# PSUM layout of the two-bank block products (FFN output, mLSTM projections and output projection), with the SBUF placement of their moving operands

A Trainium2 kernel in raw Bass, reviewed for correctness before it was run.

## The reference

~~~python
import jax, jax.numpy as jnp
from jax import lax
import numpy as np
D_MODEL = 1024
BATCH = 1
SEQ = 512
DEPTH = 2
DEC_BATCH = 1
DEC_SEQ = 64
PAST_LEN = 128
CHUNK = 64
N_MIXERS = 2
N_POOL_LAYERS = (DEPTH + 1) // N_MIXERS
N_MLSTM_LAYERS = DEPTH // N_MIXERS
POOL_WINDOWS = (2, 4, 8, 16)
POOL_GROUPS = len(POOL_WINDOWS)
POOL_GROUP_WIDTH = D_MODEL // POOL_GROUPS
POOL_HIST = max(POOL_WINDOWS) - 1
MLSTM_HEADS = 4
MLSTM_DQK = D_MODEL // (2 * MLSTM_HEADS)
MLSTM_DV = D_MODEL // MLSTM_HEADS
MLSTM_QK = MLSTM_HEADS * MLSTM_DQK
MLSTM_V = MLSTM_HEADS * MLSTM_DV
MLSTM_IN = 2 * MLSTM_QK + 2 * MLSTM_V + 2 * MLSTM_HEADS
D_FF = 2816
EPS = 1e-6
kernel_name = 'pool_mlstm_macaron_stream_step'
def _rmsnorm(x, g):
    x32 = x.astype(jnp.float32)
    y = x32 * lax.rsqrt(jnp.mean(x32 * x32, axis=-1, keepdims=True) + EPS) * g.astype(jnp.float32)
    return y.astype(x.dtype)
def _swiglu(u, w_in, w_out):
    h = u @ w_in
    a, b = h[..., :D_FF], h[..., D_FF:]
    return (jax.nn.silu(a) * b) @ w_out
def _pool_mixer(u, hist, pos0, w_pool, b_pool, scale):
    B, S, _ = u.shape
    ext = jnp.concatenate([hist.astype(u.dtype), u], axis=1)
    ext32 = ext.astype(jnp.float32)
    csum = jnp.pad(jnp.cumsum(ext32, axis=1), ((0, 0), (1, 0), (0, 0)))
    pos = pos0 + jnp.arange(S)
    hi = csum[:, POOL_HIST + 1:POOL_HIST + 1 + S]
    means = []
    for g, w in enumerate(POOL_WINDOWS):
        c = slice(g * POOL_GROUP_WIDTH, (g + 1) * POOL_GROUP_WIDTH)
        lo = csum[:, POOL_HIST + 1 - w:POOL_HIST + 1 - w + S, c]
        cnt = jnp.minimum(pos + 1, w).astype(jnp.float32)
        means.append((hi[..., c] - lo) / cnt[None, :, None])
    d = jnp.concatenate(means, axis=-1) - ext32[:, POOL_HIST:]
    d = d.reshape(B, S, POOL_GROUPS, POOL_GROUP_WIDTH)
    y = jnp.einsum('bsgc,gce->bsge', d, w_pool.astype(jnp.float32)).reshape(B, S, D_MODEL)
    y = (y + b_pool.astype(jnp.float32)) * scale.astype(jnp.float32)
    return y.astype(u.dtype), ext[:, -POOL_HIST:]
def _mlstm_cell(q, k, v, log_i, log_f, C0, n0, m0):
    B, S, H, _ = q.shape
    L = min(CHUNK, S)
    NC = S // L
    def blocks(a):
        a = a.reshape((B, NC, L, H) + a.shape[3:])
        return jnp.moveaxis(a, (1, 3), (0, 2))
    causal = jnp.tril(jnp.ones((L, L), dtype=bool))
    def step(carry, xs):
        C, n, m = carry
        qc, kc, vc, ic, fc = xs
        b = jnp.cumsum(fc, axis=-1)
        log_d = jnp.where(causal, b[..., :, None] - b[..., None, :] + ic[..., None, :], -jnp.inf)
        log_state = b + m[..., None]
        m_t = jnp.maximum(jnp.max(log_d, axis=-1), log_state)
        w_intra = jnp.exp(log_d - m_t[..., None])
        w_state = jnp.exp(log_state - m_t)
        s = jnp.einsum('bhtd,bhsd->bhts', qc, kc) * w_intra
        num = jnp.einsum('bhts,bhsv->bhtv', s, vc) + w_state[..., None] * jnp.einsum('bhvd,bhtd->bhtv', C, qc)
        den = jnp.sum(s, axis=-1) + w_state * jnp.einsum('bhd,bhtd->bht', n, qc)
        h = num / jnp.maximum(jnp.abs(den), jnp.exp(-m_t))[..., None]
        m_new = m_t[..., -1]
        w_carry = jnp.exp(b[..., -1] + m - m_new)
        w_write = jnp.exp(b[..., -1:] - b + ic - m_new[..., None])
        C_new = w_carry[..., None, None] * C + jnp.einsum('bhsv,bhsd->bhvd', vc * w_write[..., None], kc)
        n_new = w_carry[..., None] * n + jnp.einsum('bhs,bhsd->bhd', w_write, kc)
        return (C_new, n_new, m_new), h
    init = (C0.astype(jnp.float32), n0.astype(jnp.float32), m0.astype(jnp.float32))
    xs = (blocks(q), blocks(k), blocks(v), blocks(log_i), blocks(log_f))
    (C, n, m), h = lax.scan(step, init, xs)
    h = jnp.moveaxis(h, (0, 2), (1, 3)).reshape(B, S, H, MLSTM_DV)
    return h, (C, n, m)
def _mlstm_mixer(u, C0, n0, m0, w_in, b_i, b_f, g_norm, w_out):
    B, S, _ = u.shape
    p = u @ w_in
    o0 = 2 * MLSTM_QK + MLSTM_V
    g0 = o0 + MLSTM_V
    q = p[..., :MLSTM_QK].astype(jnp.float32).reshape(B, S, MLSTM_HEADS, MLSTM_DQK) * (MLSTM_DQK ** -0.5)
    k = p[..., MLSTM_QK:2 * MLSTM_QK].astype(jnp.float32).reshape(B, S, MLSTM_HEADS, MLSTM_DQK)
    v = p[..., 2 * MLSTM_QK:o0].astype(jnp.float32).reshape(B, S, MLSTM_HEADS, MLSTM_DV)
    o = p[..., o0:g0].astype(jnp.float32)
    log_i = p[..., g0:g0 + MLSTM_HEADS].astype(jnp.float32) + b_i.astype(jnp.float32)
    log_f = jax.nn.log_sigmoid(p[..., g0 + MLSTM_HEADS:].astype(jnp.float32) + b_f.astype(jnp.float32))
    h, state = _mlstm_cell(q, k, v, log_i, log_f, C0, n0, m0)
    h = h * lax.rsqrt(jnp.mean(h * h, axis=-1, keepdims=True) + EPS)
    h = h.reshape(B, S, MLSTM_V) * g_norm.astype(jnp.float32)
    y = (jax.nn.sigmoid(o) * h).astype(u.dtype) @ w_out
    return y, state
def _trunk(x, pool_hist, mC, mn, mm, pos0, norm_ffn1, ffn1_w_in, ffn1_w_out, norm_mix, pool_w, pool_b,
           pool_scale, mlstm_w_in, mlstm_b_i, mlstm_b_f, mlstm_norm, mlstm_w_out, norm_ffn2, ffn2_w_in,
           ffn2_w_out, norm_final):
    pool_new, C_new, n_new, m_new = [], [], [], []
    for i in range(DEPTH):
        j = i // N_MIXERS
        x = x + 0.5 * _swiglu(_rmsnorm(x, norm_ffn1[i]), ffn1_w_in[i], ffn1_w_out[i])
        u = _rmsnorm(x, norm_mix[i])
        if i % N_MIXERS == 0:
            y, hist = _pool_mixer(u, pool_hist[j], pos0, pool_w[j], pool_b[j], pool_scale[j])
            pool_new.append(hist.astype(pool_hist.dtype))
        else:
            y, (C, n, m) = _mlstm_mixer(u, mC[j], mn[j], mm[j], mlstm_w_in[j], mlstm_b_i[j], mlstm_b_f[j],
                                        mlstm_norm[j], mlstm_w_out[j])
            C_new.append(C.astype(mC.dtype))
            n_new.append(n.astype(mn.dtype))
            m_new.append(m.astype(mm.dtype))
        x = x + y
        x = x + 0.5 * _swiglu(_rmsnorm(x, norm_ffn2[i]), ffn2_w_in[i], ffn2_w_out[i])
    return _rmsnorm(x, norm_final), jnp.stack(pool_new), jnp.stack(C_new), jnp.stack(n_new), jnp.stack(m_new)
def setup_inputs(seed: int = 0) -> dict:
    key = jax.random.key(seed)
    ks = jax.random.split(key, 24)
    f32 = jnp.float32
    def nrm(k, shape, scale):
        return jax.random.normal(k, shape, f32) * scale
    b_f = jnp.broadcast_to(jnp.linspace(3.0, 6.0, MLSTM_HEADS, dtype=f32), (N_MLSTM_LAYERS, MLSTM_HEADS))
    return {
        'x_prompt': nrm(ks[0], (BATCH, SEQ, D_MODEL), 1.0),
        'x_sample': nrm(ks[1], (DEC_BATCH, DEC_SEQ, D_MODEL), 1.0),
        'state_pool': nrm(ks[2], (N_POOL_LAYERS, DEC_BATCH, POOL_HIST, D_MODEL), 1.0),
        'state_mlstm_C': nrm(ks[3], (N_MLSTM_LAYERS, DEC_BATCH, MLSTM_HEADS, MLSTM_DV, MLSTM_DQK), 0.1),
        'state_mlstm_n': nrm(ks[4], (N_MLSTM_LAYERS, DEC_BATCH, MLSTM_HEADS, MLSTM_DQK), 0.1),
        'state_mlstm_m': nrm(ks[5], (N_MLSTM_LAYERS, DEC_BATCH, MLSTM_HEADS), 0.5),
        'norm_ffn1': 1.0 + nrm(ks[6], (DEPTH, D_MODEL), 0.05),
        'ffn1_w_in': nrm(ks[7], (DEPTH, D_MODEL, 2 * D_FF), D_MODEL ** -0.5),
        'ffn1_w_out': nrm(ks[8], (DEPTH, D_FF, D_MODEL), D_FF ** -0.5),
        'norm_mix': 1.0 + nrm(ks[9], (DEPTH, D_MODEL), 0.05),
        'pool_w': nrm(ks[10], (N_POOL_LAYERS, POOL_GROUPS, POOL_GROUP_WIDTH, POOL_GROUP_WIDTH), POOL_GROUP_WIDTH ** -0.5),
        'pool_b': nrm(ks[11], (N_POOL_LAYERS, D_MODEL), 0.02),
        'pool_scale': 1.0 + nrm(ks[12], (N_POOL_LAYERS, D_MODEL), 0.1),
        'mlstm_w_in': nrm(ks[13], (N_MLSTM_LAYERS, D_MODEL, MLSTM_IN), D_MODEL ** -0.5),
        'mlstm_b_i': nrm(ks[14], (N_MLSTM_LAYERS, MLSTM_HEADS), 0.1),
        'mlstm_b_f': b_f + nrm(ks[15], (N_MLSTM_LAYERS, MLSTM_HEADS), 0.1),
        'mlstm_norm': 1.0 + nrm(ks[16], (N_MLSTM_LAYERS, MLSTM_V), 0.05),
        'mlstm_w_out': nrm(ks[17], (N_MLSTM_LAYERS, MLSTM_V, D_MODEL), MLSTM_V ** -0.5),
        'norm_ffn2': 1.0 + nrm(ks[18], (DEPTH, D_MODEL), 0.05),
        'ffn2_w_in': nrm(ks[19], (DEPTH, D_MODEL, 2 * D_FF), D_MODEL ** -0.5),
        'ffn2_w_out': nrm(ks[20], (DEPTH, D_FF, D_MODEL), D_FF ** -0.5),
        'norm_final': 1.0 + nrm(ks[21], (D_MODEL,), 0.05),
    }
def reference(x_prompt, x_sample, state_pool, state_mlstm_C, state_mlstm_n, state_mlstm_m, norm_ffn1,
              ffn1_w_in, ffn1_w_out, norm_mix, pool_w, pool_b, pool_scale, mlstm_w_in, mlstm_b_i, mlstm_b_f,
              mlstm_norm, mlstm_w_out, norm_ffn2, ffn2_w_in, ffn2_w_out, norm_final):
    weights = (norm_ffn1, ffn1_w_in, ffn1_w_out, norm_mix, pool_w, pool_b, pool_scale, mlstm_w_in, mlstm_b_i,
               mlstm_b_f, mlstm_norm, mlstm_w_out, norm_ffn2, ffn2_w_in, ffn2_w_out, norm_final)
    B = x_prompt.shape[0]
    zero_pool = jnp.zeros((N_POOL_LAYERS, B, POOL_HIST, D_MODEL), state_pool.dtype)
    zero_C = jnp.zeros((N_MLSTM_LAYERS, B, MLSTM_HEADS, MLSTM_DV, MLSTM_DQK), state_mlstm_C.dtype)
    zero_n = jnp.zeros((N_MLSTM_LAYERS, B, MLSTM_HEADS, MLSTM_DQK), state_mlstm_n.dtype)
    zero_m = jnp.zeros((N_MLSTM_LAYERS, B, MLSTM_HEADS), state_mlstm_m.dtype)
    y_prompt, pool_p, C_p, n_p, m_p = _trunk(x_prompt, zero_pool, zero_C, zero_n, zero_m, 0, *weights)
    y_sample, pool_s, C_s, n_s, m_s = _trunk(x_sample, state_pool, state_mlstm_C, state_mlstm_n,
                                             state_mlstm_m, PAST_LEN, *weights)
    return (y_prompt, y_sample, pool_p, C_p, n_p, m_p, pool_s, C_s, n_s, m_s)
_drawn_inputs = setup_inputs
def setup_inputs(seed=0):
    import zlib
    import numpy as np
    out = dict(_drawn_inputs(seed))
    spreads = {}
    factors = {'state_mlstm_n': 8.0, 'state_mlstm_m': 8.0, 'mlstm_norm': 3.12}
    for name, (base, spread) in spreads.items():
        noise = np.random.default_rng([zlib.crc32(name.encode()), seed]).standard_normal(out[name].shape)
        drawn = base * np.exp(spread * noise) if base else spread * noise
        out[name] = __import__('jax').numpy.asarray(drawn.astype(out[name].dtype))
    for name, factor in factors.items():
        out[name] = (out[name] * factor).astype(out[name].dtype)
    return out
~~~

## The kernel before

This version passed the check below.

Parts that the change does not touch are left out, as marked.

~~~python
import concourse.bass as bass
from concourse import mybir
P = 128
D_MODEL = 1024
DT = D_MODEL // P
KP = DT // 2
SEQ, DEC_SEQ = 512, 64
TOK = SEQ + DEC_SEQ
HALF = TOK // 2
D_FF = 2816
FT = D_FF // P
PAIRS = FT // 2
HIST = 15
GROUPS = 4
U_STRIDE = (TOK + HIST + 15) // 16 * 16
IN, NEXT, START, LAST, BAND = 0, 128, 128 + HIST, 128 + 2 * HIST, 128 + 2 * HIST + DEC_SEQ
HEADS = 4
DV = 256
C_ROW = (HEADS * (DV + 1) * 4 + 31) // 32 * 32
CH = 128
NB = SEQ // CH + 1
EPS = 1e-6
N_PROJ = 3 * DT
ENTRY = 4 * P
RING = 8
OUT_UNIT = (6, 5)
PIECES = ("nB11", "T1", "nB21", "nB22", "nT3", "T2", "nT4")
MOVING = {"M1": "nB11", "M2": "nB21", "M3": "nB22", "M4": "nT4", "M5": "T1", "M6": "T2", "M7": "nT3"}
# ... lines 29 to 40 left out
COLD, WARM = product_orders()
def order_of(f, ph):
    return COLD if f < 2 and ph == 0 else WARM
ROOT_AT = (6, 6, 4, 5)
TURN_ROOT_AT = ((9, 10), (9, 10), (5, 6, 7, 8), (6, 7, 8, 9))
PARTS = ((0, 2), (2, 4), (4, 7))
# ... lines 47 to 99 left out
AT, KEYS, PLACE, LEAVES, RAW_AFTER, SLOT, TURN = unit_tables()
U_POOL, U_M, U_MOUT, U_END = AT["pool", 0], AT["gates",], AT["mout", 0], len(KEYS)
def encoder_step(nc, a):
    F32, F32R = mybir.dt.float32, mybir.dt.float32r
    ALU, ACT = mybir.AluOpType, mybir.ActivationFunctionType
# ... lines 105 to 110 left out
    def sb(name, shape, dt=F32, at=None):
        size = 4
        for s in shape[1:]:
            size *= s
        return nc.alloc_sbuf_tensor_at(name, shape, dt, offset=region(size) if at is None else at)
    x = sb("x", [P, DT, TOK])
    def align(size, residue=0):
        place[0] += (residue - place[0]) % size
    align(256)
    u_at = region(KP * 7 * 2 * HALF * 4)
    u7 = sb("u7", [P, KP, 7, 2, HALF], F32R, at=u_at)
    align(256, 128)
    up_at = u_at + KP * 2 * 7 * HALF * 4 - 2 * DT * U_STRIDE * 4
    up_hi = sb("up_hi", [P, DT, U_STRIDE], F32R, at=up_at)
    up_lo = sb("up_lo", [P, DT, U_STRIDE], F32R, at=up_at + DT * U_STRIDE * 4)
    um_at = u_at + KP * 2 * 7 * HALF * 4 - 2 * DT * TOK * 4
    um_hi = sb("um_hi", [P, DT, TOK], F32R, at=um_at)
    um_lo = sb("um_lo", [P, DT, TOK], F32R, at=um_at + DT * TOK * 4)
    raw_at = region(9 * ENTRY * 4)
    raw_a12_odd = sb("raw_a12_odd", [P, ENTRY])
    w_raw = sb("w_raw", [P, 2, 2 * ENTRY], at=raw_at)
    raw_a12 = [sb("raw_a12", [P, ENTRY], at=raw_at), raw_a12_odd]
    raw_a22 = sb("raw_a22", [P, ENTRY], at=raw_at + ENTRY * 4)
    raw_z = [sb(f"raw_z{s}", [P, ENTRY], at=raw_at + (2 + s) * ENTRY * 4) for s in range(2)]
    raw_y = [sb(f"raw_y{s}", [P, ENTRY], at=raw_at + (4 + 2 * s) * ENTRY * 4) for s in range(2)]
    raw_x = [sb(f"raw_x{s}", [P, ENTRY], at=raw_at + (5 + 2 * s) * ENTRY * 4) for s in range(2)]
    w_hi, w_lo = sb("w_hi", [P, RING * ENTRY], F32R), sb("w_lo", [P, RING * ENTRY], F32R)
    rstd = sb("rstd", [P, TOK])
    rows_at = region(4 * TOK * 4)
    tmp = sb("tmp", [P, 2, TOK], at=rows_at)
    sumsq, sq = sb("sumsq", [P, TOK], at=rows_at + 2 * TOK * 4), sb("sq", [P, TOK], at=rows_at + 3 * TOK * 4)
    side_at = region(7 * HALF * 4)
    side = sb("side", [P, 7, HALF], at=side_at)
    xt_at = region(TOK * 4)
    xt = sb("xt", [P, TOK], at=xt_at)
    s1_buf = [side[:, 0, :], xt[:, 0:HALF]]
    s5_buf = [side[:, 1 + s, :] for s in range(2)]
    s2_buf = [side[:, 3 + s, :] for s in range(2)]
    up_buf = [side[:, 5 + s, :] for s in range(2)]
    hall = region(2 * PAIRS * TOK * 4)
    hall_end = hall + 2 * PAIRS * TOK * 4
    h_hi = sb("h_hi", [P, PAIRS, TOK], F32R, at=hall)
    h_lo = sb("h_lo", [P, PAIRS, TOK], F32R, at=hall + PAIRS * TOK * 4)
    stages = [sb(f"stage{k}", [P, 7, HALF], at=hall + k * 7 * HALF * 4) for k in range(KP)]
    hist = sb("hist", [P, DT, HIST])
    gains, ngains = sb("gains", [P, 7, DT]), sb("ngains", [P, 7, DT])
    vecs = sb("vecs", [P, 3, DT])
    pool_bs = sb("pool_bs", [P, DT])
    mean_w = sb("mean_w", [P, P])
    warm = sb("warm", [P, 1])
    rms_col = sb("rms_col", [P, 40])
    ident = sb("ident", [P, P])
    eps_col, one_col = sb("eps_col", [P, 1]), sb("one_col", [P, 1])
    gate_b, m_first = sb("gate_b", [4, 2]), sb("m_first", [4, 1])
    cols = sb("cols", [P, 44])
# ... lines 166 to 198 left out
    sel_r = sb("sel_r", [4, HEADS, P], F32R, at=side_at + C_ROW)
    m_hi = sb("m_hi", [4, TOK], F32R, at=xt_at)
    m_lo = sb("m_lo", [4, TOK], F32R, at=raw_at + 4 * ENTRY * 4 + HEADS * TOK * 4)
    assert 4 * ENTRY * 4 + (HEADS + 1) * TOK * 4 <= 10 * ENTRY * 4
    later = sb("later", [P, P], at=side_at + C_ROW + HEADS * P * 4)
    assert C_ROW + (HEADS * P + P) * 4 <= 7 * HALF * 4
    sq8_at = hall + KP * 7 * HALF * 4
    sq8 = sb("sq8", [P, DT, TOK], at=sq8_at)
    assert sq8_at + DT * TOK * 4 <= hall_end
    assert GROUPS * BAND <= 2 * TOK
    row = [sb(f"row{n}", [4, TOK], at=rows_at + n * TOK * 4) for n in range(4)]
    r_a, r_f, r_e, r_m = row
    ps = nc.alloc_psum_tensor("ps", [P, 8, 512], F32)
    def pair(b):
        return ps[:, b:b + 2, 0:HALF]
    def halves(ap):
        return ap.rearrange("p (h n) -> p h n", h=2)
    def f32(ap):
        return ap.bitcast(F32)
    def p_bank(n):
        return ps[:, n % 3, 0:HALF]
    def r_bank(n):
        return ps[:, 3 + n % 2, 0:HALF]
    def q_bank(f, ph, n):
        return ps[:, 2 if n == 1 and order_of(f.i, ph) is COLD else 5, 0:HALF]
    def out_bank(j):
        return 4 + 2 * (j % 2)
    sem = nc.alloc_semaphore
    raw_landed = [sem(f"raw_landed{s}") for s in range(2)]
    a12_landed, a22_landed = [sem(f"a12_landed{s}") for s in range(2)], sem("a22_landed")
    a11_landed = [sem(f"a11_landed{s}") for s in range(2)]
# ... lines 230 to 256 left out
    class Ffn:
        def __init__(self, i, norm, w_in, w_out):
            self.i, self.norm, self.w_in, self.w_out = i, norm, w_in, w_out
        def unit(self, ph, *what):
            return AT[(self.i, ph) + what]
        def pair(self, ph, n):
            return (self.i * 2 + ph) * PAIRS + n
    ffn_a = Ffn(0, 0, a["ffn1_in"][0], a["ffn1_out"][0])
# ... lines 265 to 267 left out
    N_POOL, N_MIX, N_FINAL = 1, 4, 6
    THIRD = HALF // 3
    SQ_FINAL = (2 * DT - 4) + 2 * (2 * DT - 2)
    GROUPS_OUT = (((0, 4), (4, 8)), ((0, 3), (3, 6), (6, 8)))
    SUM_TURN = {N_POOL: 1, 3: 2, N_MIX: 3, 5: 4, N_FINAL: 5}
# ... lines 273 to 305 left out
    SAMPLE_COL = 39
# ... lines 307 to 317 left out
    AFTER_V = [[("cols", 0), ("mb", 0)], [("mb", 1), ("mb", 2)], [("mb", 3), ("vt", 0)],
               [("vt", 1), ("sk", 0)], [("vt", 2), ("sk", 1)], [("vt", 3), ("sk", 2)],
               [("vt", 4), ("vt", 5), ("sk", 3)], [("vt", 6), ("sk", 4)], [("vt", 7)]]
    ITEM_AT = [sum(map(len, AFTER_V[:t])) for t in range(10)]
    ALL_ITEMS = sum(AFTER_V, [])
# ... lines 323 to 325 left out
    IN_O = [(("vt", 7), ("upd", 0)), (("out", 0), ("upd", 1)), (("out", 1), ("upd", 2)),
            (("out", 2), ("upd", 3)), (("out", 3), ("upd", 4)), (("out", 4), None),
            (None, None), (None, None)]
    ROUNDS = [(0, 2, CH), (2, 4, CH), (4, 5, DEC_SEQ)]
# ... lines 330 to 332 left out
    with block as block:
        @block.sync
        def _(sp):
# ... lines 336 to 419 left out
            for h in range(2):
                at = slice(h * HALF, (h + 1) * HALF)
                for first, end in GROUPS_OUT[h]:
                    count += 1
                    sp.wait_ge(out_ready, count)
                    sp.dma_start(a["y"][:, first:end, at], x[:, first:end, at]).then_inc(stores, 16)
            sp.wait_ge(stores, 16 * count)
        @block.gpsimd
        def _(pool):
# ... lines 429 to 440 left out
            steps = [0]
            def square(j, first, last, done=sumsq_ready):
                if first:
                    pool.tensor_tensor(sumsq[:, :], x[:, j, :], x[:, j, :], ALU.mult).then_inc(sq_step, 1)
# ... lines 445 to 456 left out
            def squares_after(norm, tiles, count=DT):
                if tiles[0] == 0:
                    pool.wait_ge(norm_psum, norm)
                for j in tiles:
                    pool.wait_ge(x_ready, DT * norm + j + 1)
                    square(j, j == 0, j == count - 1)
            def add_s1(f, ph, n):
# ... lines 464 to 548 left out
        def _(act):
# ... lines 550 to 554 left out
            def hi(u):
# ... lines 556 to 587 left out
                if u == U_M:
                    src = w_raw[:, SLOT[u], 0:64].rearrange("p (k g c) -> p k g c", k=8, g=2)
                    dst = w_hi[:, PLACE[u]:PLACE[u] + 8 * P].rearrange("p (k g c) -> p k g c", k=8, g=4)
                    act.activation(dst[:, :, 0:2, 0:4], src, ACT.Copy).then_inc(hi_split, 1)
                else:
                    act.activation(w_hi[:, PLACE[u]:PLACE[u] + cols], src, ACT.Copy).then_inc(hi_split, 1)
# ... lines 594 to 704 left out
            def pool_bias(j):
# ... lines 706 to 708 left out
                act.activation(x[:, j, :], x[:, j, :], ACT.Identity, bias=pool_bs[:, j:j + 1]) \
                    .then_inc(bias_added, 1)
            def ffn_out(f, ph, following=None, norm=None, dst=None, square=None):
                for j in range(DT):
                    ahead(f.unit(ph, "out", j, 0))
                    if square is not None and j == DT - 1:
                        last_square(square)
                    if following is not None or norm is not None:
                        act.wait_ge(x_ready, DT * (f.norm + 1) + j + 1)
                    if norm is not None:
                        u_high(j, norm, dst)
# ... lines 720 to 783 left out
            def pool_z(g):
# ... lines 785 to 789 left out
                for c in (2, 3):
                    last = act.activation(z[:, g, c, :], z_place(g, c, P), ACT.Copy,
                                          scale=rms_col[:, c:c + 1])
                last.then_inc(z_act, 1)
            def pool_even(g):
                act.wait_ge(x_ready, 2 * DT + 2 * g + 2)
                negs_even(ffn_b, g)
                u7_high(ffn_b, g, 0)
# ... lines 798 to 861 left out
            def item(kind, n, k):
                b = 4 + 2 * (k % 2)
                if kind == "mb":
                    act.wait_ge(core_psum, k + 1)
                    act.activation(halves(m_b[:, n, :]), pair(b), ACT.Copy).then_inc(act_took, 1)
                elif kind == "vt":
                    act.wait_ge(core_psum, k + 1)
# ... lines 869 to 873 left out
                elif kind == "sk":
# ... lines 875 to 883 left out
                    if n >= 1:
                        before = n - 1 if n < NB - 1 else 4
                        for h in range(HEADS):
                            last = act.activation(m_b[:, h, c0:c0 + L], m_b[:, h, c0:c0 + L], ACT.Exp,
                                                  scale=-1.0, bias=mend[:, before, h:h + 1])
                        last.then_inc(q_factor, 1)
            for t in range(DT):
                ahead(U_M + 9 + t)
# ... lines 892 to 902 left out
            for j in range(DT):
# ... lines 904 to 908 left out
                elif middle:
                    c = middle[1]
                    _, L = block_cols(c)
                    act.wait_ge(out_read, c + 1)
                    for h in range(HEADS):
                        last = act.activation(junk[0:L, :], v_one[0:L, c, h, 0:DV], ACT.Square,
                                              accum_out=ssum[0:L, c, h:h + 1])
                        if h < HEADS - 1:
                            last.then_inc(act_order, 1)
                            order += 1
                            act.wait_ge(act_order, order)
                    last.then_inc(squares, 1)
                if j == 3:
                    variance_root(0)
# ... lines 923 to 926 left out
                if j == 5:
                    variance_root(2)
                act.wait_ge(proj_read, 18 + j + 1)
                act.activation(og[:, j, :], og[:, j, :], ACT.Sigmoid).then_inc(og_ready, 1)
            act.wait_ge(state_ready, NB)
# ... lines 932 to 937 left out
            def mix_square(j):
                act.wait_ge(x_ready, 5 * DT + j + 1)
                if j == 0:
                    act.wait_ge(norm_psum, 5)
# ... lines 942 to 944 left out
            for j in range(DT - 1):
                ahead(U_MOUT + j)
                act.wait_ge(x_ready, 5 * DT + j + 1)
                if j % 2 == 0:
                    negs_even(ffn_d, j // 2)
# ... lines 950 to 964 left out
            upto(ffn_d.unit(0, "M7", 0))
            act.wait_ge(x_ready, 6 * DT)
            negs_odd(ffn_d, KP - 1)
            u7_high(ffn_d, 3, 1)
# ... lines 969 to 1009 left out
        def _(dve):
# ... lines 1011 to 1053 left out
            def sums_even(f, kp):
                st = even_stage(f, kp)
                gain = gains[:, f.norm, 2 * kp:2 * kp + 1]
                dve.wait_ge(negs_made[0], KP * f.i + kp + 1)
                dve.scalar_tensor_tensor(st[:, 1, :], x[:, 2 * kp, HALF:TOK], gain, st[:, 0, :],
                                         ALU.mult, ALU.add).then_inc(sums_made[0], 1)
            def sums_odd(f, kp):
                st = stage(f, kp)
                even, odd = gains[:, f.norm, 2 * kp:2 * kp + 1], gains[:, f.norm, 2 * kp + 1:2 * kp + 2]
                dve.wait_ge(negs_made[1], KP * f.i + kp + 1)
                link(dve.scalar_tensor_tensor(st[:, 4, :], x[:, 2 * kp, HALF:TOK], even, st[:, 3, :],
                                              ALU.mult, ALU.add))
# ... lines 1066 to 1069 left out
            def u7_low(f, kp, part):
                dve.wait_ge(u7_hi[part], KP * f.i + kp + 1)
                first, end = PARTS[part]
                src = stage(f, kp)[:, first:end, :] if part else even_stage(f, kp)
                dve.tensor_tensor(u7[:, kp, first:end, 1, :], src,
                                  f32(u7[:, kp, first:end, 0, :]), ALU.subtract).then_inc(u7_made[part], 1)
            def add_last(norm):
                dve.wait_ge(sq_last, 1)
                dve.wait_ge(sumsq_ready, SUM_TURN[norm])
                dve.tensor_tensor(sumsq[:, :], sumsq[:, :], sq[:, :], ALU.add).then_inc(sumsq_full, 1)
            def rstd_of(norm):
                dve.wait_ge(norm_root, norm + 1)
                dve.reciprocal(rstd[:, :], rstd[:, :]).then_inc(rstd_ready, 1)
                dve.wait_ge(rstd_ready, norm + 1)
            def rstd_part(norm, q):
                dve.wait_ge(norm_root, norm + 1)
                at = slice(q * (TOK // 4), (q + 1) * (TOK // 4))
                part = dve.reciprocal(rstd[:, at], rstd[:, at])
                if q == 3:
                    part.then_inc(rstd_ready, 1)
            def rstd_cols(norm, n):
                dve.wait_ge(norm_root, norm + 1)
                dve.reciprocal(rms_col[:, 0:n], rms_col[:, 0:n])
                dve.reciprocal(rms_col[0:DEC_SEQ, SAMPLE_COL:SAMPLE_COL + 1],
                               rms_col[0:DEC_SEQ, SAMPLE_COL:SAMPLE_COL + 1]).then_inc(rstd_ready, 1)
                dve.wait_ge(rstd_ready, norm + 1)
            def scaled(dst, bank):
                return dve.tensor_tensor(halves(dst), pair(bank), halves(rstd[:, :]), ALU.mult)
            def gate_one(f, ph, n):
                g = f.pair(ph, n)
                dve.wait_ge(unit_used, f.unit(ph, "M2", n) + 1)
                dve.wait_ge(s1_copied, g + 1)
                if g >= 2:
                    dve.wait_ge(h_ready, g - 1)
                dve.scalar_tensor_tensor(tmp[:, n % 2, 0:HALF], s1_buf[n % 2], -1.0, q_bank(f, ph, n), ALU.mult, ALU.subtract) \
                    .then_inc(gate_first, 1)
            def gate_two(f, ph, n):
                g = f.pair(ph, n)
                dve.wait_ge(unit_used, f.unit(ph, "M3", n) + 1)
                dve.scalar_tensor_tensor(tmp[:, n % 2, HALF:TOK], s2_buf[n % 2], -1.0, r_bank(n),
                                         ALU.mult, ALU.subtract).then_inc(gate_second, 1)
                if ph == 0 and n == 0:
                    for q in range(len(TURN_ROOT_AT[f.i]), 4):
# ... lines 1113 to 1133 left out
            def h_low(f, ph, n):
                dve.wait_ge(h_hi_ready, f.pair(ph, n) + 1)
                dve.tensor_tensor(h_lo[:, n, :], tmp[:, n % 2, :], f32(h_hi[:, n, :]), ALU.subtract) \
                    .then_inc(h_ready, 1)
# ... lines 1138 to 1156 left out
                    if order_of(f.i, ph) is COLD and prod == "M6" and n < 2:
                        pass
                    elif (prod, n) != ("M3", PAIRS - 2) and (n < PAIRS - 1 or prod in ("M1", "M5", "M7")):
                        ahead(u)
                h_mul(f, ph, PAIRS - 1)
                ahead(f.unit(ph, "M4", PAIRS - 1))
                h_low(f, ph, PAIRS - 1)
            def ffn_out(f, ph, following=None, norm=None, tiles=None, count=0, square=None):
                for j in range(DT):
                    ahead(f.unit(ph, "out", j, 0))
                    dve.wait_ge(unit_used, f.unit(ph, "out", j, 1) + 1)
                    if j and ph:
                        dve.wait_ge(x_ready, DT * (f.norm + 1) + j)
                    elif j:
                        dve.wait_ge(x_part, DT * f.i + j)
                    dve.tensor_tensor(halves(x[:, j, :]), halves(x[:, j, :]), pair(out_bank(j)), ALU.add) \
                        .then_inc(x_ready if ph else x_part, 1)
                    if following is not None:
                        if j % 2:
                            sums_odd(following, j // 2)
                        else:
                            sums_even(following, j // 2)
                    if norm == N_POOL:
                        dve.wait_ge(x_ready, DT * (f.norm + 1) + j + 1)
                        for s, end in enumerate((SEQ, TOK)):
                            made = dve.tensor_scalar(state[:, s, j, :], x[:, j, end - HIST:end],
                                                     gains[:, N_POOL, j:j + 1], None, ALU.mult)
                        made.then_inc(state_step, 1)
                    if square is not None and j == DT - 1:
                        add_last(square)
                        if norm is not None:
# ... lines 1188 to 1218 left out
            dve.tensor_tensor(pool_bs[:, :], vecs[:, 0, :], vecs[:, 1, :], ALU.mult) \
                .then_inc(x_ready, DT)
            first_sums(0)
            first_odd(1)
# ... lines 1223 to 1244 left out
            def pool_z(g):
                dve.wait_ge(unit_used, U_POOL + g + 1)
                for c in range(2):
                    last = dve.tensor_scalar(z[:, g, c, :], z_place(g, c, P), rms_col[:, c:c + 1], None,
                                             ALU.mult)
                last.then_inc(z_dve, 1)
            def pool_x(g):
                for m in range(2):
# ... lines 1253 to 1258 left out
                for m in range(2):
                    j = 2 * g + m
                    dve.scalar_tensor_tensor(x[:, j, SEQ:TOK], ps[:, sample_bank(g), j * DEC_SEQ:(j + 1) * DEC_SEQ],
                                             vecs[:, 1, j:j + 1], x[:, j, SEQ:TOK], ALU.mult, ALU.add) \
                        .then_inc(x_ready, 1)
            def pool_even(g):
                dve.wait_ge(x_ready, 2 * DT + 2 * g + 2)
                sums_even(ffn_b, g)
                u7_low(ffn_b, g, 0)
# ... lines 1268 to 1272 left out
            for s in range(2):
                last = dve.tensor_tensor(state[:, s, :, :], state[:, s, :, :],
                                         rms_col[:, 4 + HIST * s:4 + HIST * (s + 1)].unsqueeze(1)
                                         .to_broadcast([P, DT, HIST]), ALU.mult)
            last.then_inc(state_made, 1)
            pool_z(1)
            pool_x(0)
# ... lines 1280 to 1283 left out
            pool_x(1)
            dve.wait_ge(x_ready, 2 * DT + 4)
            sums_even(ffn_b, 1)
            u7_low(ffn_b, 0, 2)
# ... lines 1288 to 1290 left out
            pool_x(2)
            dve.wait_ge(x_ready, 2 * DT + 6)
            sums_even(ffn_b, 2)
            pool_x(3)
            u7_low(ffn_b, 2, 0)
            dve.wait_ge(x_ready, 2 * DT + 8)
            sums_even(ffn_b, 3)
            sums_odd(ffn_b, 1)
# ... lines 1299 to 1310 left out
            ffn_out(ffn_b, 0)
            ffn_in(ffn_b, 1)
            ffn_out(ffn_b, 1, following=ffn_c)
            ffn_in(ffn_c, 0)
            ffn_out(ffn_c, 0)
            ffn_in(ffn_c, 1)
            ffn_out(ffn_c, 1, norm=N_MIX, tiles=(um_hi, um_lo), count=DT)
            ahead(U_M)
            rstd_of(N_MIX)
            dve.wait_ge(unit_used, U_M + 1)
            for dst, at in ((r_f, 32), (r_e, 96), (r_a, 0), (r_m, 64)):
                last = dve.tensor_tensor(halves(dst[:, :]), ps[at:at + 4, 4:6, 0:HALF],
                                         halves(rstd[at:at + 4, :]), ALU.mult)
            last.then_inc(proj_read, 2)
            dve.wait_ge(unit_used, U_M + 2)
            dve.scalar_tensor_tensor(halves(q_t[:, 0, :]), pair(2), float(P) ** -0.5,
                                     halves(rstd[:, :]), ALU.mult, ALU.mult).then_inc(proj_read, 1)
            dve.wait_ge(proj_read, 2)
            link(dve.scalar_tensor_tensor(r_f[:, :], r_f[:, :], gate_b[:, 1:2], r_e[:, :], ALU.add, ALU.add))
            dve.scalar_tensor_tensor(r_a[:, :], r_a[:, :], gate_b[:, 0:1], r_m[:, :], ALU.add, ALU.add)
            dve.scalar_tensor_tensor(r_e[:, :], r_f[:, :], -1.0, r_f[:, :], ALU.mult, ALU.max) \
                .then_inc(gate_abs, 1)
            for g in range(1, 9):
                dve.wait_ge(unit_used, U_M + g + 1)
                b = 2 * (g % 2)
                if 1 < g <= 4:
                    dve.scalar_tensor_tensor(halves(q_t[:, g - 1, :]), pair(b), float(P) ** -0.5,
                                             halves(rstd[:, :]), ALU.mult, ALU.mult).then_inc(proj_read, 1)
                elif g > 4:
                    scaled(k_t[:, g - 5, :], b).then_inc(proj_read, 1)
                if g == 2:
                    dve.wait_ge(gate_log, 1)
                    link(dve.scalar_tensor_tensor(r_f[:, :], r_f[:, :], 0.0, r_e[:, :], ALU.min, ALU.subtract))
                    dve.tensor_tensor_scan(r_e[:, 0:SEQ], r_f[:, 0:SEQ], r_f[:, 0:SEQ], 0.0, ALU.add, ALU.min)
                    link(dve.tensor_tensor_scan(r_e[:, SEQ:TOK], r_f[:, SEQ:TOK], r_f[:, SEQ:TOK], 0.0,
                                                ALU.add, ALU.min))
                if g == 3:
                    link(dve.tensor_tensor(r_a[:, :], r_a[:, :], r_e[:, :], ALU.subtract))
                    dve.tensor_tensor_scan(r_m[:, 0:SEQ], r_a[:, 0:SEQ], r_a[:, 0:SEQ], 0.0, ALU.max, ALU.max)
                    link(dve.tensor_tensor_scan(r_m[:, SEQ:TOK], r_a[:, SEQ:TOK], r_a[:, SEQ:TOK],
                                                m_first[:, :], ALU.max, ALU.max))
                    dve.tensor_tensor(r_f[:, :], r_e[:, :], r_m[:, :], ALU.add).then_inc(rows_ready, 1)
                if g == 6:
# ... lines 1354 to 1356 left out
            def item(kind, n, k):
# ... lines 1358 to 1374 left out
                elif kind == "sk":
# ... lines 1376 to 1379 left out
                    for h in range(HEADS):
                        last = dve.scalar_tensor_tensor(probs[0:L, h, c0:c0 + L], m_b[0:L, h, c0:c0 + L],
                                                        cols[0:L, a0 + h:a0 + h + 1], later[0:L, 0:L],
                                                        ALU.subtract, ALU.max)
                    last.then_inc(expo_ready, 1)
                    dve.wait_ge(factors_ready, 1)
                    dve.wait_ge(core_psum, k + 1)
# ... lines 1387 to 1396 left out
            for t in range(DT):
                dve.wait_ge(unit_used, U_M + 9 + t + 1)
                scaled(og[:, t, :], 2 * ((9 + t) % 2)).then_inc(proj_read, 1)
                ahead(U_M + 9 + t)
                for k, (kind, n) in enumerate(AFTER_V[t], ITEM_AT[t]):
                    item(kind, n, k)
            def chunk(kind, c):
                _, L = block_cols(c)
                old, new = old_state(c)
                if kind == "upd":
# ... lines 1407 to 1415 left out
                    for h in range(HEADS):
                        last = dve.scalar_tensor_tensor(
                            c_st[new][:, h, :], c_st[old][:, h, :],
                            carry[:, c - 1:c, h], ps[:, 4 + h, 0:DV + 1], ALU.mult, ALU.add)
                    last.then_inc(state_ready, 1)
                elif kind == "out":
                    dve.wait_ge(out_psum, c + 1)
                    dve.tensor_copy(v_one[0:L, c, :, :], ps[0:L, 4:8, 0:DV + 1]).then_inc(out_read, 1)
            def variance(r):
# ... lines 1425 to 1433 left out
                link(dve.tensor_tensor(v, d, d, ALU.mult))
                dve.tensor_tensor(v, v, ssum[0:L, first:end, :], ALU.mult).then_inc(var_ready, 1)
            def head_scale(r):
                first, end, L = ROUNDS[r]
# ... lines 1438 to 1455 left out
            for j in range(DT):
# ... lines 1457 to 1466 left out
                dve.wait_ge(unit_used, U_M + 17 + j + 1)
                scaled(og[:, j, :], 2 * ((17 + j) % 2)).then_inc(proj_read, 1)
                if j == 5:
                    variance(2)
# ... lines 1471 to 1475 left out
                    variance(0)
                elif j == 3:
                    head_scale(0)
                elif j == 4:
                    variance(1)
                elif j == 5:
                    head_scale(2)
            for j in range(2, DT):
                y_gate(j)
                y_low(j - 1)
                if j == 3:
                    ahead(U_MOUT - 1)
            y_low(DT - 1)
            for j in range(DT):
                dve.wait_ge(unit_used, U_MOUT + j + 1)
                dve.tensor_tensor(halves(x[:, j, :]), halves(x[:, j, :]),
                                  pair(out_bank(j) if j >= 2 else 2 * j), ALU.add).then_inc(x_ready, 1)
                if j < DT - 1:
                    ahead(U_MOUT + j)
                if j in (1, 3, 5):
                    sums_even(ffn_d, j // 2)
                    sums_odd(ffn_d, j // 2)
                if j == 1:
                    for part in range(3):
                        u7_low(ffn_d, 0, part)
                elif j == 3:
                    u7_low(ffn_d, 1, 0)
                elif j == DT - 2:
                    sums_even(ffn_d, KP - 1)
                    dve.wait_ge(u_free, 2)
                    u7_low(ffn_d, 1, 1)
                    u7_low(ffn_d, 1, 2)
# ... lines 1508 to 1532 left out
                                         ident[0:THIRD, 0:THIRD].unsqueeze(1).to_broadcast([THIRD, 3, THIRD]),
                                         float(D_MODEL), col.unsqueeze(2).to_broadcast([THIRD, 3, THIRD]),
                                         ALU.mult, ALU.mult).then_inc(half_diag, 1)
            def out_group(h, i):
                first, end = GROUPS_OUT[h][i]
                part = x[:, first:end, h * HALF:(h + 1) * HALF]
                dve.wait_ge(half_spread, h + 1)
                dve.wait_ge(x_scaled, end if end < DT else DT + h)
                dve.tensor_tensor(part, part, ps[:, 1 + 2 * h, 0:HALF].unsqueeze(1).to_broadcast([P, end - first, HALF]),
                                  ALU.mult).then_inc(out_ready, 1)
            for j in range(DT - 1):
                ahead(ffn_d.unit(1, "out", j, 0))
                dve.wait_ge(unit_used, ffn_d.unit(1, "out", j, 1) + 1)
                if j:
                    dve.wait_ge(x_ready, 6 * DT + j)
                dve.tensor_tensor(halves(x[:, j, :]), halves(x[:, j, :]), pair(out_bank(j)), ALU.add) \
                    .then_inc(x_ready, 1)
                ahead(ffn_d.unit(1, "out", j, 1))
            add_half(0)
            turn_half(0)
            out_group(0, 0)
            add_half(1)
            out_group(0, 1)
            turn_half(1)
            for i in range(3):
                out_group(1, i)
        @block.tensor
        def _(pe):
            def passes(u, kk, m_h, m_l):
                w = slice(PLACE[u] + kk * P, PLACE[u] + (kk + 1) * P)
                return (w_hi[:, w], m_h), (w_hi[:, w], m_l), (w_lo[:, w], m_h)
            def block_mm(u, kk, k, bank, first, last):
                for p, (w, m) in enumerate(passes(u, kk, *k)):
                    for h in range(2):
                        mm = pe.matmul(ps[:, bank + h, 0:HALF], w, m[:, h * HALF:(h + 1) * HALF],
                                       start=first and p == 0, stop=last and p == 2)
                return mm
            def product_mm(f, ph, prod, n, kp):
                u = f.unit(ph, prod, n)
                dst = r_bank(n) if prod in ("M5", "M3") else q_bank(f, ph, n) if prod == "M2" else p_bank(n)
                piece = PIECES.index(MOVING[prod])
                for p, (w, m) in enumerate(passes(u, kp, u7[:, kp, piece, 0, :], u7[:, kp, piece, 1, :])):
                    mm = pe.matmul(dst, w, m, start=prod in ("M1", "M2", "M5") and kp == 0 and p == 0,
                                   stop=kp == KP - 1 and p == 2,
                                   skip_group_check=prod in ("M3", "M4", "M6", "M7"))
                if kp == KP - 1:
                    mm.then_inc(unit_used, 1)
            def product_waits(f, ph, prod, n):
                g = f.pair(ph, n)
                pe.wait_ge(lo_split, f.unit(ph, prod, n) + 1)
                if prod == "M1" and g >= 3:
# ... lines 1584 to 1586 left out
                elif prod == "M5" and g >= 2:
                    pe.wait_ge(gate_second, g - 1 if n >= 2 else g - n)
                    if n == 1 and ph == 0:
                        pe.wait_ge(x_ready, DT * f.norm + DT - 1)
                    elif n == 1:
                        pe.wait_ge(x_part, DT * f.i + DT - 1)
# ... lines 1593 to 1617 left out
            def ffn_in(f, ph):
# ... lines 1619 to 1626 left out
                for products in groups:
# ... lines 1628 to 1636 left out
                    for kp in range(KP):
                        if ph == 0 and part not in seen:
                            pe.wait_ge(u7_made[part], KP * f.i + kp + 1)
                        for prod, n in products:
                            product_mm(f, ph, prod, n, kp)
                        if order is COLD and products[0] == ("M6", 0):
                            norm_tiles(f, ((2, 3), (4,), (5,), (6, 7))[kp] if f is ffn_a else (4 + kp,))
                        elif f is ffn_b and ph == 0 and products[0] == ("M1", 0) and kp == 1:
                            pe.wait_ge(x_ready, 2 * DT + 6)
                            norm_tiles(f, range(4))
                    seen.add(part)
            def ffn_out(f, ph, tiles=DT):
                base = f.pair(ph, 0)
                for j in range(tiles):
# ... lines 1651 to 1659 left out
                    else:
                        pe.wait_ge(x_ready, DT * (f.norm + 1) + j - 1)
                    k = 0
                    for s, size in enumerate(OUT_UNIT):
# ... lines 1664 to 1676 left out
            def u_tile(k):
                return um_hi[:, k, :], um_lo[:, k, :]
            def project(n, bank, inside={}, each=None):
                pe.wait_ge(lo_split, n + 1)
                for k in range(DT):
# ... lines 1682 to 1696 left out
            def norm_hist():
# ... lines 1698 to 1700 left out
                mm.then_inc(hist_psum, 1)
            def project_two(n, bank, ready, base, ahead=None):
                for k in range(DT):
                    if ahead:
# ... lines 1705 to 1737 left out
            def pool_windows(g):
                pe.wait_ge(z_dve, g + 1)
                pe.wait_ge(z_act, g + 1)
                for m in range(2):
                    j = 2 * g + m
                    if 0 < g < GROUPS - 1:
                        pe.wait_ge(x_ready, 2 * DT + j - 1)
                    zs = [z[:, g, c, m * P:(m + 1) * P] for c in range(NB - 1)]
                    bank = window_bank(g) + m
# ... lines 1747 to 1777 left out
            pe.wait_ge(lo_split, U_M + 1)
            pe.wait_ge(x_ready, 5 * DT - 1)
            def gates_mm(k):
                pe.wait_ge(u_ready, DT + k + 1)
# ... lines 1782 to 1797 left out
            for g in range(2, 9):
                if g > 2:
                    pe.wait_ge(proj_read, g)
                project(U_M + g, 2 * (g % 2))
            def row_cols(c):
# ... lines 1803 to 1809 left out
            def item(kind, n, k):
# ... lines 1811 to 1826 left out
                elif kind == "vt":
                    pe.wait_ge(proj_read, 10 + n + 1)
                    for c in range(NB - 1):
                        pe.transpose(ps[:, b, c * CH:(c + 1) * CH], og[:, n, c * CH:(c + 1) * CH], ident[:, :])
# ... lines 1831 to 1865 left out
            for t in range(DT):
                pe.wait_ge(proj_read, 9 + t)
                inside = {}
                if t == 1:
# ... lines 1870 to 1894 left out
            for j in range(DT):
                pe.wait_ge(proj_read, 17 + j)
                if j < DT - 1:
                    middle, behind = IN_O[j]
# ... lines 1899 to 1902 left out
            heads_back(2)
            pe.wait_ge(proj_read, 26)
            project_two(U_MOUT, 0, y_lo, 0, ahead=lambda k: heads_back(k + 2) if 0 < k < DT - 2 else None)
            for j in range(2, DT):
                if j == 2:
                    pe.wait_ge(y_read, DT)
                elif j >= 4:
                    pe.wait_ge(x_ready, 5 * DT + j - 1)
                project(U_MOUT + j, out_bank(j), each=u_free if j == DT - 1 else None)
            def last_half(h, first, end):
                at = slice(h * HALF, (h + 1) * HALF)
                for k in range(first, end):
# ... lines 1915 to 1939 left out
            ffn_out(ffn_d, 1, DT - 1)
            pe.wait_ge(x_ready, 6 * DT + DT - 2)
            for s in range(2):
                pe.wait_ge(lo_split, ffn_d.unit(1, "out", DT - 1, s) + 1)
# ... lines 1944 to 1967 left out
def kernel(x_prompt, x_sample, state_pool, state_mlstm_C, state_mlstm_n, state_mlstm_m, norm_ffn1,
# ... lines 1969 to 2009 left out
    for name, v in ins.items():
        arrays["in_" + name] = np.ascontiguousarray(v)
        aps[name] = nc.dram_tensor("in_" + name, v.shape, mybir.dt.from_np(v.dtype), kind="ExternalInput").ap()
    for name, shape in outs.items():
        aps[name] = nc.dram_tensor("out_" + name, shape, mybir.dt.float32, kind="ExternalOutput").ap()
# ... lines 2015 to 2028 left out
~~~

## The change

Each block product covers 576 tokens and needs two PSUM banks. The change splits it at token 256 instead of 288 and puts the first part at the end of one bank and the rest at the start of the next, so the result is one contiguous run of 576 words. VectorE then reads it through a flat `whole(b)` view instead of a two-piece `pair(b)` view. The moving operands `um_hi`/`um_lo` and `h_hi`/`h_lo` are placed at residue 128 modulo 256 bytes to suit the new slice starts.

~~~diff
--- before.py
+++ after.py
@@ -6,8 +6,9 @@
 KP = DT // 2
 SEQ, DEC_SEQ = 512, 64
 TOK = SEQ + DEC_SEQ
 HALF = TOK // 2
+CUT = 256
 D_FF = 2816
 FT = D_FF // P
 PAIRS = FT // 2
 HIST = 15
@@ -122,9 +123,9 @@
     align(256, 128)
     up_at = u_at + KP * 2 * 7 * HALF * 4 - 2 * DT * U_STRIDE * 4
     up_hi = sb("up_hi", [P, DT, U_STRIDE], F32R, at=up_at)
     up_lo = sb("up_lo", [P, DT, U_STRIDE], F32R, at=up_at + DT * U_STRIDE * 4)
-    um_at = u_at + KP * 2 * 7 * HALF * 4 - 2 * DT * TOK * 4
+    um_at = u_at + KP * 2 * 7 * HALF * 4 - 2 * DT * TOK * 4 + 128
     um_hi = sb("um_hi", [P, DT, TOK], F32R, at=um_at)
     um_lo = sb("um_lo", [P, DT, TOK], F32R, at=um_at + DT * TOK * 4)
     raw_at = region(9 * ENTRY * 4)
     raw_a12_odd = sb("raw_a12_odd", [P, ENTRY])
@@ -146,8 +147,9 @@
     s1_buf = [side[:, 0, :], xt[:, 0:HALF]]
     s5_buf = [side[:, 1 + s, :] for s in range(2)]
     s2_buf = [side[:, 3 + s, :] for s in range(2)]
     up_buf = [side[:, 5 + s, :] for s in range(2)]
+    align(256, 128)
     hall = region(2 * PAIRS * TOK * 4)
     hall_end = hall + 2 * PAIRS * TOK * 4
     h_hi = sb("h_hi", [P, PAIRS, TOK], F32R, at=hall)
     h_lo = sb("h_lo", [P, PAIRS, TOK], F32R, at=hall + PAIRS * TOK * 4)
@@ -210,8 +212,12 @@
     r_a, r_f, r_e, r_m = row
     ps = nc.alloc_psum_tensor("ps", [P, 8, 512], F32)
     def pair(b):
         return ps[:, b:b + 2, 0:HALF]
+    def whole(b):
+        return ps[:, b:b + 2, :].rearrange("p b n -> p (b n)")[:, CUT:CUT + TOK]
+    def cut(b, h):
+        return ps[:, b, CUT:2 * CUT] if h == 0 else ps[:, b + 1, 0:TOK - CUT]
     def halves(ap):
         return ap.rearrange("p (h n) -> p h n", h=2)
     def f32(ap):
         return ap.bitcast(F32)
@@ -1093,9 +1099,9 @@
                 dve.reciprocal(rms_col[0:DEC_SEQ, SAMPLE_COL:SAMPLE_COL + 1],
                                rms_col[0:DEC_SEQ, SAMPLE_COL:SAMPLE_COL + 1]).then_inc(rstd_ready, 1)
                 dve.wait_ge(rstd_ready, norm + 1)
             def scaled(dst, bank):
-                return dve.tensor_tensor(halves(dst), pair(bank), halves(rstd[:, :]), ALU.mult)
+                return dve.tensor_tensor(dst, whole(bank), rstd[:, :], ALU.mult)
             def gate_one(f, ph, n):
                 g = f.pair(ph, n)
                 dve.wait_ge(unit_used, f.unit(ph, "M2", n) + 1)
                 dve.wait_ge(s1_copied, g + 1)
@@ -1168,9 +1174,9 @@
                     if j and ph:
                         dve.wait_ge(x_ready, DT * (f.norm + 1) + j)
                     elif j:
                         dve.wait_ge(x_part, DT * f.i + j)
-                    dve.tensor_tensor(halves(x[:, j, :]), halves(x[:, j, :]), pair(out_bank(j)), ALU.add) \
+                    dve.tensor_tensor(x[:, j, :], x[:, j, :], whole(out_bank(j)), ALU.add) \
                         .then_inc(x_ready if ph else x_part, 1)
                     if following is not None:
                         if j % 2:
                             sums_odd(following, j // 2)
@@ -1322,10 +1328,10 @@
                 last = dve.tensor_tensor(halves(dst[:, :]), ps[at:at + 4, 4:6, 0:HALF],
                                          halves(rstd[at:at + 4, :]), ALU.mult)
             last.then_inc(proj_read, 2)
             dve.wait_ge(unit_used, U_M + 2)
-            dve.scalar_tensor_tensor(halves(q_t[:, 0, :]), pair(2), float(P) ** -0.5,
-                                     halves(rstd[:, :]), ALU.mult, ALU.mult).then_inc(proj_read, 1)
+            dve.scalar_tensor_tensor(q_t[:, 0, :], whole(2), float(P) ** -0.5,
+                                     rstd[:, :], ALU.mult, ALU.mult).then_inc(proj_read, 1)
             dve.wait_ge(proj_read, 2)
             link(dve.scalar_tensor_tensor(r_f[:, :], r_f[:, :], gate_b[:, 1:2], r_e[:, :], ALU.add, ALU.add))
             dve.scalar_tensor_tensor(r_a[:, :], r_a[:, :], gate_b[:, 0:1], r_m[:, :], ALU.add, ALU.add)
             dve.scalar_tensor_tensor(r_e[:, :], r_f[:, :], -1.0, r_f[:, :], ALU.mult, ALU.max) \
@@ -1333,10 +1339,10 @@
             for g in range(1, 9):
                 dve.wait_ge(unit_used, U_M + g + 1)
                 b = 2 * (g % 2)
                 if 1 < g <= 4:
-                    dve.scalar_tensor_tensor(halves(q_t[:, g - 1, :]), pair(b), float(P) ** -0.5,
-                                             halves(rstd[:, :]), ALU.mult, ALU.mult).then_inc(proj_read, 1)
+                    dve.scalar_tensor_tensor(q_t[:, g - 1, :], whole(b), float(P) ** -0.5,
+                                             rstd[:, :], ALU.mult, ALU.mult).then_inc(proj_read, 1)
                 elif g > 4:
                     scaled(k_t[:, g - 5, :], b).then_inc(proj_read, 1)
                 if g == 2:
                     dve.wait_ge(gate_log, 1)
@@ -1487,10 +1493,10 @@
                     ahead(U_MOUT - 1)
             y_low(DT - 1)
             for j in range(DT):
                 dve.wait_ge(unit_used, U_MOUT + j + 1)
-                dve.tensor_tensor(halves(x[:, j, :]), halves(x[:, j, :]),
-                                  pair(out_bank(j) if j >= 2 else 2 * j), ALU.add).then_inc(x_ready, 1)
+                dve.tensor_tensor(x[:, j, :], x[:, j, :], whole(out_bank(j) if j >= 2 else 2 * j), ALU.add) \
+                    .then_inc(x_ready, 1)
                 if j < DT - 1:
                     ahead(U_MOUT + j)
                 if j in (1, 3, 5):
                     sums_even(ffn_d, j // 2)
@@ -1544,9 +1550,9 @@
                 ahead(ffn_d.unit(1, "out", j, 0))
                 dve.wait_ge(unit_used, ffn_d.unit(1, "out", j, 1) + 1)
                 if j:
                     dve.wait_ge(x_ready, 6 * DT + j)
-                dve.tensor_tensor(halves(x[:, j, :]), halves(x[:, j, :]), pair(out_bank(j)), ALU.add) \
+                dve.tensor_tensor(x[:, j, :], x[:, j, :], whole(out_bank(j)), ALU.add) \
                     .then_inc(x_ready, 1)
                 ahead(ffn_d.unit(1, "out", j, 1))
             add_half(0)
             turn_half(0)
@@ -1562,11 +1568,10 @@
                 w = slice(PLACE[u] + kk * P, PLACE[u] + (kk + 1) * P)
                 return (w_hi[:, w], m_h), (w_hi[:, w], m_l), (w_lo[:, w], m_h)
             def block_mm(u, kk, k, bank, first, last):
                 for p, (w, m) in enumerate(passes(u, kk, *k)):
-                    for h in range(2):
-                        mm = pe.matmul(ps[:, bank + h, 0:HALF], w, m[:, h * HALF:(h + 1) * HALF],
-                                       start=first and p == 0, stop=last and p == 2)
+                    for h, at in enumerate((slice(0, CUT), slice(CUT, TOK))):
+                        mm = pe.matmul(cut(bank, h), w, m[:, at], start=first and p == 0, stop=last and p == 2)
                 return mm
             def product_mm(f, ph, prod, n, kp):
                 u = f.unit(ph, prod, n)
                 dst = r_bank(n) if prod in ("M5", "M3") else q_bank(f, ph, n) if prod == "M2" else p_bank(n)
~~~

## The check

The check is the build for the chip, then a run in the instruction-level simulator with its race detector on. The run must end, and the outputs must be finite and agree with the reference within bounds. The ways it can end:

A. it passes
B. a data race: two accesses to the same memory (SBUF, PSUM or DRAM) that nothing orders, a PSUM bank conflict among them
C. a semaphore race: a wait that different increments can meet, or an increment or clear that is not ordered with a wait and can change what the wait sees
D. deadlock or hang: instructions wait on each other for ever, whether the build finds the cycle, the simulator stops, or the run times out
E. NaN or inf turns up in an output or on the way
F. wrong values: finite, but they differ from the reference by more than the check allows
G. a read of memory that was never written or still holds another tile's data, or an access out of bounds
H. the build refuses the kernel: no space, an operand or instruction that the hardware rules do not allow, or a check of the builder such as low-precision accumulation
I. the chip stops the program with an error

## The review, before the run

**Layout arithmetic.** `cut(b, 0)` is bank b, columns 256:512, and takes tokens 0:256. `cut(b, 1)` is bank b+1, columns 0:320, and takes tokens 256:576. `whole(b)` flattens two banks to 1024 words and takes 256:832, which is exactly those words in token order. Neither matmul crosses a bank (columns 256:512 and 0:320, both inside the bank's 512). The flattening is legal because the bank step is 512 words. VectorE already read two banks per instruction through `pair`. Its operands are now all [128, 576] fp32.

**Writers against readers.** `block_mm` takes its weights from `passes(u, ...)`, so it serves only units held in `w_hi`/`w_lo`. Its visible consumers are `scaled` (k, v, o), the two q reads, the FFN add, the mout add and the last FFN loop. All six now use `whole`.

These keep the old halves:
- The gate rows, `ps[at:at + 4, 4:6, 0:HALF]`. Hi and lo weights are packed into four 32-column groups and summed afterwards (`r_f` + `r_e`), so this is a separate matmul routine and not the three-pass `block_mm`.
- The "mb" copy through `pair(b)`, which is fed by the `sel_r` row broadcast.
- `last_half`/`add_half`, which carry their own `slice(h * HALF, ...)`.

The bodies of `gates_mm` and `add_half` are not shown, so this rests on inference. A missed reader would give wrong values.

**Bank reuse.** Every block still owns banks b and b+1, and no wait moved. FFN output uses 4/5 and 6/7, and PE waits for `x_part` or `x_ready` before reuse. Projections alternate 0/1 and 2/3 under `proj_read`, while the mLSTM items stay in 4 to 7. `project_two` fills 0 to 3. Columns 288:512 of bank b are newly written. A result parked there by other code would be lost, but no shown code parks one during a block. `start` clears the same bank as before, and returning the last matmul still covers both parts.

**The `um` shift.** The u7 region is 64512 bytes and `um` is 36864, both multiples of 256. Moving `um_at` up by 128 makes `um_lo` end 128 bytes past u7. The existing `align(256, 128)` before `raw_at` leaves exactly that 128-byte gap, so `um` ends where `raw_at` begins and does not overlap it.

**`um` against u7 of the last FFN.** One u7 piece is 2304 bytes, the same as one `um` tile.
- Before, kp=1 covered `um_hi` tiles 0 and 1, kp=2 covered `um_hi` 2 to 7 and `um_lo` 0, and kp=3 covered `um_lo` 1 to 7.
- After the shift, each piece also covers the last 128 bytes of the tile before it. For example, kp=2 part 0 now touches tiles 1, 2 and 3.
- `u_free` rises in ascending k, and each k reads both hi and lo, so a wait for the later tile covers the earlier one.
- The visible `dve.wait_ge(u_free, 2)` still covers kp=1, which touches only tiles 0 and 1.

**The `hall` shift.** `hall` was at residue 0, so `align(256, 128)` inserts 128 bytes. `stages`, `sq8` and `hall_end` are relative to `hall` and move together. Overlays in `side` stay inside their region by the shown assertion, and `m_hi` takes exactly the `TOK * 4` bytes of `xt`.

**Space.** The listed regions and small tensors come to about 211.6 KB after the change, against roughly 213.0 KB usable (224 KiB less the 16 KiB descriptor scratch). Some small tensors are in omitted lines. This deserves the least trust: 128 more bytes could tip the allocator.

**Semaphores.** No increment was added or dropped. The mout add and the final add keep one `x_ready` each, and `scaled` still returns the instruction that increments `proj_read`. No new deadlock or semaphore race follows.

**Numerics and initialisation.** The accumulation order per element is unchanged. Every word that `whole` reads is written by the two matmuls with `start` on the first pass.

Chances: A 85%, B 4%, C 1%, D 1%, E 0.5%, F 3%, G 1%, H 4%, I 0.5%.

Forecast: A

## The result

The version passed the check. It also gave the right result on a Trainium2 chip.

## Which parts matter

Each of these was run through the same check:

- the change without its part at lines 1172 to 1327 (from `dve.tensor_tensor(halves(x[:, j, :]), halves(x[:, j, :]), pair(out_ban`) of the kernel before: gave wrong values ("output 0 (1, 512, 1024): relative error 1.242e+00 (under 2e-2 is asked for); farthest at (0, 217, 767): 1.4666929244995117 for -4.745239734649658 / output 1 (1, 64, 1024): relative error 8.695e-01 (under 2e-2 is asked for); farthest at (0, 59, 40): 2.2018988132476807 for -1.533800482749939 / output 2 (1, 1, 15, 1024): relative error 4.069e-01 (under 2e-2 is asked for); farthest at (0, 0, 12, 613): -1.876281976699829 for -0.07181186974048615")
- the change without its part at lines 1337 to 1492 (from `dve.scalar_tensor_tensor(halves(q_t[:, g - 1, :]), pair(b), float(P) *`) of the kernel before: gave wrong values ("output 0 (1, 512, 1024): relative error 1.043e+00 (under 2e-2 is asked for); farthest at (0, 109, 40): 2.7650859355926514 for -2.418799638748169 / output 1 (1, 64, 1024): relative error 1.090e+00 (under 2e-2 is asked for); farthest at (0, 58, 839): -2.309143543243408 for 2.725294828414917 / output 2 (1, 1, 15, 1024): relative error 2.985e-06 (under 2e-2 is asked for); farthest at (0, 0, 12, 926): -3.6781609058380127 for -3.6781857013702393")
- the change without its part at lines 1548 to 1568 (from `dve.tensor_tensor(halves(x[:, j, :]), halves(x[:, j, :]), pair(out_ban`) of the kernel before: read memory that it had not written, or went out of bounds ("RuntimeError: Attempt to read data for psum tensor ps (id: 1) accessed memory that's partially uninitialized")

## Why

**One layout, many readers.** `block_mm` writes its first part with `cut(b, 0)`, which is bank b, words 256:512, tokens 0:256. Its second part is bank b+1, words 0:320, tokens 256:576. `whole(b)` flattens the two banks to 1024 words and takes 256:832, the same words in token order. The writer and every reader of these blocks had to move together, and three runs with a part left out support it.

- With the changes at lines 1172 to 1327 left out (the FFN add and the first q tile), outputs 0, 1 and 2 are wrong. Here `pair(b)` takes words 0:288 of bank b, where the block wrote only from 256. From bank b+1 it puts tokens 256:544 at 288:576. The run says wrong values, so the foreign words read had been written earlier.
- With lines 1337 to 1492 left out (the later q tiles and the mout add), outputs 0 and 1 are wrong. Output 2, the pool state, stays at 2.985e-06, because the pool layer comes before the mLSTM.
- With lines 1548 to 1568 left out (the last FFN add and `block_mm`), the writer goes back to 0:288 of each bank while other readers use `whole`. Words 288:512 of bank b then lack this block's data. The run reports "memory that's partially uninitialized", though it does not say which read met it first.

**A condition hidden in `CUT`.** `cut(b, 0)` ends at `2 * CUT`, so the run is unbroken only because 2 · 256 = 512. With `CUT = 224` the first part would end at word 448 and `whole` would read 64 words, 448:512, that the block did not write (not run).

**Bank reuse.** Each block still occupies banks b and b+1, and the old waits passed the race check. DVE waits for `dve.wait_ge(unit_used, f.unit(ph, "out", j, 1) + 1)`. The FFN output tile j returns to the banks of tile j-2, and `pe.wait_ge(x_ready, DT * (f.norm + 1) + j - 1)` requires tiles 0 to j-2 to be added; the other branch of that wait lies in lines left out. The mout loop has the same count from `j >= 4`. `block_mm` still returns the second matmul of the last pass. The Trainium skill's TensorE page says matmuls complete in program order, so that one completion covers both parts.

**The moved `um` tiles.** Relative to `u_at`, `um_hi` tile k now starts at 27776 + 2304k. u7 entry kp=1 spans 16128:32256, so it meets tiles 0 and 1 only. `dve.wait_ge(u_free, 2)` stands before its parts 1 and 2, and its part 0 ends at 20736, below every tile. A shift of 128 bytes the other way would start tile 2 at 32128, inside kp=1, where that wait does not reach (not run). At the upper end, `um_lo` ends at 64640, which is where `align(256, 128)` puts `raw_at`. A shift of 256 would overlap the raw buffers (not run).

**`hall`.** The extra `align(256, 128)` moves `stages`, `sq8`, `h_hi` and `h_lo` together, since all are placed from `hall`. The build accepted the space.

**Not settled.** No run leaves out the two address changes or the `scaled` change alone. The purpose of the 128-byte residue, and any gain in speed, are not shown. Most of the ACT-side waits before the writes to u7 entries 1 to 3 lie in lines left out. The passing race check covers them, not a count made here.

## On a chip

This version also gave the right result on a Trainium2 chip, so nothing about its values is left open for that run; speed is not shown. The Trainium skill's PSUM page says PSUM keeps what earlier kernels left, so a mismatch of writer and reader could read stale numbers on a chip where the simulator stopped with an uninitialised read (not run).

## The review in hindsight

The forecast was right. The step that decided it was listing every visible consumer of `block_mm` ("All six now use `whole`") and setting apart the gate rows, the "mb" copy and `last_half`/`add_half` as fed by other matmuls. Two of the runs with a part left out confirm that leaving a group of readers on the old layout is fatal. The review's "A missed reader would give wrong values" names the failure that two of the three show.

The `um` arithmetic was also done with real offsets and holds on recount: kp=1 touches tiles 0 and 1 only, and `um_lo` ends at `raw_at`.

One condition went unstated. The layout paragraph checks the numbers for `CUT = 256` without saying that the contiguity depends on `2 * CUT` being the bank's 512 words. That condition can be read from `ps[:, b, CUT:2 * CUT]`. It does not affect the forecast.

The place it trusted least, the SBUF space, was no problem.

## What to carry to other kernels

When a PSUM result changes its place inside its banks, list every reader of that writer and change them together; here each of the three runs that left some readers or the writer on the old layout gave wrong values or an uninitialised read. Stale words that some earlier product wrote in the same tensor can come back as finite wrong numbers, so a run without an uninitialised-read error does not show that the layouts agree. When an overlaid buffer moves by a few bytes, recount which tiles each overlapping write now touches and compare that with the semaphore value it waits for.
